# A change to a kernel

A Trainium2 kernel in Tile. Each change is traced through the code before it is run; then its result is given, and at the end why.

## The inputs

From the reference program:

~~~python
D_MODEL = 1024
BATCH = 1
SEQ = 256
DEPTH = 1
GLA_HEADS = 4
GLA_DK = D_MODEL // 16
GLA_DV = D_MODEL // 8
GLA_LOWRANK = 16
GLA_TAU = 16.0
GLA_CHUNK = 64
MOBA_HEADS = 4
MOBA_DH = 128
MOBA_BLOCK = 256
MOBA_TOPK = 3
MOBA_QCHUNK = 32
NUM_BUCKETS = 32
MAX_DISTANCE = 128
MAX_EXACT = NUM_BUCKETS // 2
D_FF = 2816
FFN_RES = 0.5
EPS = 1e-6
N_MOD = 9
GLA_QK_W = GLA_HEADS * GLA_DK
GLA_V_W = GLA_HEADS * GLA_DV
MOBA_W = MOBA_HEADS * MOBA_DH
IN_SIZES = (GLA_QK_W, GLA_QK_W, GLA_V_W, GLA_LOWRANK, GLA_V_W, MOBA_W, MOBA_W, MOBA_W, D_MODEL, D_MODEL)
IN_WIDTH = sum(IN_SIZES)
kernel_name = "hybrid_gla_moba_macaron_adaln"
_drawn_inputs = setup_inputs
def setup_inputs(seed: int = 0) -> dict:
    key = jax.random.key(seed)
    ks = jax.random.split(key, 24)
    L, D, F = DEPTH, D_MODEL, D_FF
    nrm = lambda k, shape, fan_in: jax.random.normal(k, shape, jnp.float32) * (fan_in ** -0.5)
    gain = lambda k, shape: 1.0 + 0.05 * jax.random.normal(k, shape, jnp.float32)
    return {
        "x": jax.random.normal(ks[0], (BATCH, SEQ, D), jnp.float32),
        "c": jax.random.normal(ks[1], (BATCH, D), jnp.float32),
        "w_ada": nrm(ks[2], (L, D, N_MOD * D), D) * 0.5,
        "b_ada": 0.01 * jax.random.normal(ks[3], (L, N_MOD * D), jnp.float32),
        "norm_ff1": gain(ks[4], (L, D)),
        "w_ff1_gate": nrm(ks[5], (L, D, F), D),
        "w_ff1_up": nrm(ks[6], (L, D, F), D),
        "w_ff1_down": nrm(ks[7], (L, F, D), F),
        "norm_mix": gain(ks[8], (L, D)),
        "w_in": nrm(ks[9], (L, D, IN_WIDTH), D),
        "w_gla_lr": nrm(ks[10], (L, GLA_LOWRANK, GLA_QK_W), GLA_LOWRANK),
        "b_gla_lr": 0.1 * jax.random.normal(ks[11], (L, GLA_QK_W), jnp.float32),
        "gla_norm": gain(ks[12], (L, GLA_DV)),
        "rel_bias": 0.5 * jax.random.normal(ks[13], (MOBA_HEADS, NUM_BUCKETS), jnp.float32),
        "w_br_gla": nrm(ks[14], (L, GLA_V_W, D), GLA_V_W),
        "w_br_moba": nrm(ks[15], (L, MOBA_W, D), MOBA_W),
        "w_out": nrm(ks[16], (L, D, D), D),
        "norm_ff2": gain(ks[17], (L, D)),
        "w_ff2_gate": nrm(ks[18], (L, D, F), D),
        "w_ff2_up": nrm(ks[19], (L, D, F), D),
        "w_ff2_down": nrm(ks[20], (L, F, D), F),
        "norm_final": gain(ks[21], (D,)),
    }
def setup_inputs(seed=0):
    import zlib
    import numpy as np
    out = dict(_drawn_inputs(seed))
    spreads = {}
    factors = {'b_ada': 6.799,
     'norm_ff1': 7.526,
     'norm_mix': 4.831,
     'b_gla_lr': 8.0,
     'gla_norm': 8.0,
     'rel_bias': 3.555,
     'norm_ff2': 7.758}
    for name, (base, spread) in spreads.items():
        noise = np.random.default_rng([zlib.crc32(name.encode()), seed]).standard_normal(out[name].shape)
        drawn = base * np.exp(spread * noise) if base else spread * noise
        out[name] = __import__('jax').numpy.asarray(drawn.astype(out[name].dtype))
    for name, factor in factors.items():
        out[name] = (out[name] * factor).astype(out[name].dtype)
    return out
~~~

## The kernel

This version passes the check below. Parts that the changes do not touch are left out, as marked.

~~~python
import math
from contextlib import ExitStack
import numpy as np
import concourse.bass as bass
import concourse.tile as tile
from concourse import mybir
from concourse._compat import with_exitstack
F32 = mybir.dt.float32
F32R = mybir.dt.float32r
I32 = mybir.dt.int32
AF = mybir.ActivationFunctionType
ALU = mybir.AluOpType
P = 128
S = 256
D = 1024
F = 2816
KD = D // P
NF = F // P
LEAD = 8
NATIVE = 2
WARM = (1, 1)
LOADS = """a00 a01 l00 l01 a10 a11 l10 l11 a20 a21 l20 l21 a30 a31 l30 l31 a40 a41 l40 l41 a50 a51 l50 l51 a60
         a61 l60 l61 a70 a71 l70 l71"""
LEADING = """h00 m0 n0 u0 b c0 r00 v0 n1 h01 r01 h10 d10 d11 m1 u1 c1 r10 v1 n2 h11 r11 p0 x00 x01 h20 d20 d21 m2
# ... lines 25 to 28 left out
LED = "g0 g0 g1 g0 g1 A g2 g4 g2 g3 g1 g2 g3 A g4 g3 g5 g6 g5 g7 g6 g4 g7 g6 g7 g5"
# ... lines 30 to 32 left out
SW = S + 2
UP = 320
SUM_AT = 4
SPREAD_AT = 6
RAW = 4
HL = 6
MID = 10
AHEAD = 30
NLEV = 7
# ... lines 42 to 45 left out
MIX = """F lowrank F logits qk F logs F lparts F diag dset D0 M0 F D1 F L0 D2 M1 F X0 L1 K0 F Q M2 F K1 F D3
# ... lines 47 to 52 left out
LAST = """n0 q0 n1 a0 n2 n3 q1 q2 a1 a2 q3 s1 s2 n4 a3 q4 n5 n6 s0 n7 q5 q6 q7 s3 a4 s6 a5 a6 s4 s5 s7 a7"""
# ... lines 54 to 56 left out
GV = 528
EPS = 1e-6
NEG = -1e30
NREL = 384
MOBA_SCALE = 128 ** -0.5
GLA_SCALE = 64 ** -0.5
ACCUM = [(j // 2, slice((j % 2) * S, (j % 2 + 1) * S)) for j in range(7)] + [(4, slice(0, S))]
C_BADA, C_N1, C_NM, C_N2, C_NF, C_C, C_GN = 0, 72, 80, 88, 96, 104, 112
N_COLS = 113
@with_exitstack
def hybrid_layer(ctx: ExitStack, tc: tile.TileContext, xT, cols, ident_d, tri_d, mask_d, onehot_d,
                 relT, wlr, ada, lead, gu1, dn1, win, gv, mv, gbr, wout, gu2, dn2, out):
    nc = tc.nc
    DEP = mybir.DependencyInfo(mybir.DependencyClass.NoSync, mybir.DependencyReason.DATA)
    cst = ctx.enter_context(tc.tile_pool(name="cst", bufs=1))
    wp = ctx.enter_context(tc.tile_pool(name="wp", bufs=1))
    wk = ctx.enter_context(tc.tile_pool(name="wk", bufs=1))
    dr = ctx.enter_context(tc.tile_pool(name="dr", bufs=1, space=bass.MemoryType.DRAM))
    pp = ctx.enter_context(tc.tile_pool(name="pp", bufs=1, space=bass.MemoryType.PSUM))
    def behind_of(x, other):
        if other is not None:
            tc.add_manual_dep(x.ins, other.ins.name, DEP, reason="order of issue")
        return x
    class InOrder:
        def __init__(self, engine):
            self.engine, self.last, self.on = engine, None, False
        def __getattr__(self, op):
            def call(*args, **kw):
                x = getattr(self.engine, op)(*args, **kw)
                if self.on:
                    behind_of(x, self.last)
                self.last = x if self.on else None
                return x
            return call
    vec, act, ten = InOrder(nc.vector), InOrder(nc.scalar), InOrder(nc.tensor)
    def in_order(on, *engines):
        for e in engines:
            e.on, e.last = on, None
    n_made = [0]
    def name(s):
        n_made[0] += 1
        return f"{s}_{n_made[0]}"
    def bank():
        return pp.tile([P, 512], F32, tag="b", name=name("b"), bufs=8)
    wk.tile([P, 16], F32, tag="off", name="off", bufs=1)
    def big():
        return wk.tile([P, KD, S], F32, tag="b8", name=name("b8"), bufs=2)
    def parts_tile():
        t = wk.tile([P, KD, 2, UP], F32R, tag="ub", name=name("ub"), bufs=1)
        return t[:, :, 0], t[:, :, 1]
    def mid(shape, dt=F32):
        return wk.tile(shape, dt, tag="s4", name=name("s4"), bufs=MID)
    def row(shape=(P, S), dt=F32, tag="r1", bufs=6):
        return wk.tile(list(shape), dt, tag=tag, name=name(tag), bufs=bufs)
    def blk(i):
        return slice(i * P, (i + 1) * P)
    def play(order, ops):
        for word in order.split():
            op = word.rstrip("0123456789")
            ops[op](*[int(x) for x in word[len(op):]])
    def raw_tile():
        return wp.tile([P, 4 * GV], F32, tag="raw", name=name("raw"), bufs=RAW)
    def load(src, width=2048, parts=1):
        t = raw_tile()
        for i in range(parts):
            sl = slice(i * width // parts, (i + 1) * width // parts)
            nc.sync.dma_start(t[:, sl], src[:, sl] if parts > 1 else src)
        return t
    def split(raw, lo, width=1024, later=False):
        hi = wp.tile([P, 2 * GV], F32R, tag="hi", name=name("hi"), bufs=HL)
        low = wp.tile([P, 2 * GV], F32R, tag="lo", name=name("lo"), bufs=HL)
        src = raw[:, lo:lo + width]
        with tc.high_priority(AHEAD):
            act.activation(hi[:, :width], src, AF.Copy)
        def rest():
            with tc.high_priority(AHEAD):
                vec.tensor_tensor(out=low[:, :width], in0=src, in1=hi[:, :width], op=ALU.subtract)
        if later:
            return (hi, low), rest
        rest()
        return hi, low
    def split_rows(dst_hi, dst_lo, src):
        act.activation(dst_hi, src, AF.Copy)
        vec.tensor_tensor(out=dst_lo, in0=src, in1=dst_hi, op=ALU.subtract)
    opened, last_mm = {}, [None]
    def mm(out_ap, bank_t, lhsT, rhs, stop=False):
        first = id(bank_t) not in opened
        i = ten.matmul(out_ap, lhsT, rhs, start=first, stop=stop, skip_group_check=True)
        last_mm[0] = i
        if first:
            opened[id(bank_t)] = (i, bank_t)
        else:
            tc.add_manual_dep(i.ins, opened[id(bank_t)][0].ins.name, DEP, reason="the bank's first matmul")
        return i
    def mm3(out_ap, bank_t, w, wsl, a, stop=False):
        wh, wl = w
        ah, al = a
        mm(out_ap, bank_t, wh[:, wsl], ah)
        mm(out_ap, bank_t, wh[:, wsl], al)
        mm(out_ap, bank_t, wl[:, wsl], ah, stop=stop)
    class Stream:
        def __init__(self):
            self.todo, self.ready, self.raw = [], [], {}
        def add(self, key, src, which, width=D, parts=1):
            self.todo.append((key, src, which, width, parts))
        def unit(self, key, src, **kw):
            for i in range(2):
                self.add(key, src, i, **kw)
        def prepare(self):
            key, src, which, width, parts = self.todo.pop(0)
            if key not in self.raw:
                self.raw[key] = load(src, 2 * width, parts)
            self.ready.append(split(self.raw[key], which * width, width))
        def ahead(self, n):
            while self.todo and len(self.ready) < n:
                self.prepare()
        def more(self):
            self.ahead(len(self.ready) + 1)
        def take(self):
            self.ahead(1)
            return self.ready.pop(0)
    stream = Stream()
    class Pipe:
        def __init__(self):
            self.due, self.todo, self.depth = None, [], AHEAD1
        def fetch(self):
            if self.due is not None:
                self.due()
            self.due = None
        def run(self, job):
            due = job()
            self.fetch()
            self.due = due
            stream.ahead(self.depth)
        def next(self):
            if self.todo:
                self.run(self.todo.pop(0))
    pipe = Pipe()
    colt = cst.tile([P, N_COLS], F32, name="colt")
    nc.sync.dma_start(colt, cols)
    h = big()
    for k in range(0, KD, 4):
        nc.sync.dma_start(h[:, k:k + 4, :S], xT[:, k:k + 4])
    ident = cst.tile([P, P], F32, name="ident")
    nc.scalar.dma_start(ident, ident_d)
    ones = cst.tile([P, 2], F32, name="ones")
    vec.memset(ones, 1.0)
    mhalf = cst.tile([P, 8], F32, name="mhalf")
    nc.gpsimd.memset(mhalf, -0.5)
    hsel = cst.tile([P, 2], F32, name="hsel")
    vec.memset(hsel, 0.0)
    vec.memset(hsel[0:64, 0:1], 1.0)
    vec.memset(hsel[64:128, 1:2], 1.0)
    in_order(True, vec, act, ten)
    csil = cst.tile([P, KD], F32, name="csil")
    act.activation(csil, colt[:, C_C:C_C + KD], AF.Silu)
    mods = cst.tile([P, 9, KD], F32, name="mods")
    gemv = cst.tile([P, 9, KD], F32, name="gemv")
    bada = cst.tile([P, 9, KD], F32, name="bada")
# ... lines 216 to 219 left out
    def warm(n):
        for _ in range(n):
            ten.matmul(warm_bank, ident, cact[:, :512], start=True, stop=True)
    sq = [mid([P, 4, S]), mid([P, 4, S])]
    def h_sq(i):
        act.activation(sq[i], h[:, 4 * i:4 * i + 4, :S], AF.Square)
        if i == 0:
            vec.tensor_tensor(out=sq[0][:, 0:2], in0=sq[0][:, 0:2], in1=sq[0][:, 2:4], op=ALU.add)
            vec.tensor_tensor(out=sq[0][:, 0], in0=sq[0][:, 0], in1=sq[0][:, 1], op=ALU.add)
    cact = cst.tile([P, D], F32, name="cact")
    for i in range(2):
# ... lines 231 to 235 left out
        vec.tensor_copy(cact[:, i * 512:(i + 1) * 512], pc)
    def ada_dot(raw, lo, s, j):
        src = raw[:, lo:lo + D]
        vec.scalar_tensor_tensor(src, src, 1.0, cact, op0=ALU.mult, op1=ALU.mult, accum_out=gemv[:, s, j:j + 1])
    def ada_close(s, js):
        m, g = mods[:, s, js], gemv[:, s, js]
        vec.tensor_tensor(out=m, in0=g, in1=bada[:, s, js], op=ALU.add)
        if s in gains:
            vec.tensor_tensor(out=m, in0=m, in1=colt[:, gains[s] + js.start:gains[s] + js.stop], op=ALU.mult)
        elif s in (2, 8):
            vec.tensor_scalar(m, m, 0.5, None, op0=ALU.mult)
    gains = {1: C_N1, 4: C_NM, 7: C_N2}
    class AdaQueue:
        def __init__(self, slabs):
            self.todo = [(s, q) for s in slabs for q in range(KD // 2)]
        def step(self, n=1):
            for _ in range(n):
                if not self.todo:
                    return
                s, q = self.todo.pop(0)
                raw = load(ada[4 * s + q])
                ada_dot(raw, 0, s, 2 * q)
                ada_dot(raw, D, s, 2 * q + 1)
                if q == KD // 2 - 1:
                    ada_close(s, slice(0, KD))
    def rstd(ps, dim, n):
        ms = row((P, 8), tag="tiny", bufs=4)
        vec.tensor_scalar(ms[:, :n], ps[:, :n], 1.0 / dim, EPS, op0=ALU.mult, op1=ALU.add)
        rs = row((P, 8), tag="tiny", bufs=4)
        nc.gpsimd.tensor_tensor(out=rs[:, :n], in0=ms[:, :n], in1=mhalf[:, :n], op=ALU.pow)
        return rs
    def spread(rs, ts, behind=None):
        pb = bank()
        for i, t in enumerate(ts):
            behind = behind_of(ten.transpose(pb[:, blk(i)], rs[:, t:t + 1].to_broadcast([P, P]), ident), behind)
        return pb, behind
    class Rms:
        def __init__(self, added):
            self.squares, self.parts, self.added = {}, [], added
        def square(self, i, src):
            self.squares[i] = row(tag="sq", bufs=4)
            act.activation(self.squares[i], src, AF.Square)
        def add(self, i):
            if 0 < i < self.added:
                s = row(tag="sqs", bufs=2)
                vec.tensor_tensor(out=s, in0=self.parts[0], in1=self.squares[i], op=ALU.add)
                self.parts = [s]
            else:
                self.parts.append(self.squares[i])
        def sums(self):
            ps = bank()
            for part in self.parts:
                for t in range(2):
                    mm(ps[:, t:t + 1], ps, part[:, blk(t)], ones[:, 0:1], stop=(part is self.parts[-1]))
            self.rs = rstd(ps, D, 2)
        def spread(self):
            self.rb, _ = spread(self.rs, range(2))
            return self.rb
    def all_of(steps):
        for _ in steps:
            pass
    def gated(b, t):
        sg = row(tag="sg", bufs=3)
        act.activation(sg, b[:, 0:S], AF.Silu)
        yield
        m = row(tag="m", bufs=3)
        vec.tensor_tensor(out=m, in0=sg, in1=b[:, S:2 * S], op=ALU.mult)
        yield
        split_rows(t[:, 0, :], t[:, 1, :], m)
        yield
    class Hidden:
        def __init__(self):
            self.tiles, self.n = [], 0
        def place(self, i):
            while i // 2 >= len(self.tiles):
                self.tiles.append(mid([P, 2, 2, S], F32R))
            self.n = max(self.n, i + 1)
            return self.tiles[i // 2][:, i % 2]
        def add(self, b, i=None):
            return gated(b, self.place(self.n if i is None else i))
        def add_rows(self, m, i):
            t = self.place(i)
            split_rows(t[:, 0, :], t[:, 1, :], m)
    def one_by_one(b, base, w, u):
        for k in range(KD):
            mm3(b[:, base:base + S], b, w, blk(k), (u[0][:, k, :S], u[1][:, k, :S]), stop=(k == KD - 1))
    def gate_up(hid, u):
        def run():
            b = bank()
            for c in range(2):
                one_by_one(b, c * S, stream.take(), u)
            return lambda: all_of(hid.add(b))
        return run
    def down(n, banks, hid):
        def run():
            ws = [stream.take() for _ in range(2)]
            if not banks:
                banks.extend(bank() for _ in range(5))
            for j in range(KD):
                down_block(j, ws, banks, hid.tiles[n])
        return run
    def together(parts, u):
        for k in range(KD):
            for b, base, w in parts:
                mm3(b[:, base:base + S], b, w, blk(k), (u[0][:, k, :S], u[1][:, k, :S]), stop=(k == KD - 1))
    def down_block(j, ws, banks, hid, last=False):
        b, half = ACCUM[j]
        b = banks[b]
        for i in range(2):
            mm3(b[:, half], b, ws[i], blk(j), (hid[:, i, 0, :], hid[:, i, 1, :]), stop=last and i == 1)
    def silu_ahead():
        act.activation(row((P, 1), tag="col", bufs=4), ones[:, 0:1], AF.Silu)
    class Boundary:
        def __init__(self, gate, old, scale, shift=None, added=6):
            self.gate, self.old, self.scale, self.shift = gate, old, scale, shift
            self.new, self.rms = big(), Rms(added)
            if shift is not None:
                self.uh, self.ul = parts_tile()
                m = mods[:, shift, :, None].to_broadcast([P, KD, 2])
                act.activation(self.uh[:, :, S:SW], m, AF.Copy)
                vec.tensor_tensor(out=self.ul[:, :, S:SW], in0=m, in1=self.uh[:, :, S:SW], op=ALU.subtract)
        def step(self, op, i):
            new = self.new[:, i, :S]
            if op == "n":
                b, half = ACCUM[i]
                vec.scalar_tensor_tensor(new, self.banks[b][:, half], mods[:, self.gate, i:i + 1], self.old[:, i, :S],
                                         op0=ALU.mult, op1=ALU.add)
            elif op == "q":
                self.rms.square(i, new)
            elif op == "a":
                self.rms.add(i)
            elif op == "h":
                act.activation(self.uh[:, i, :S], new, AF.Copy, scale=self.scale(i))
            elif op == "l":
                vec.scalar_tensor_tensor(self.ul[:, i, :S], new, self.scale(i), self.uh[:, i, :S], op0=ALU.mult,
                                         op1=ALU.subtract)
            elif op == "s":
                act.activation(self.old[:, i, :S], new, AF.Copy, scale=self.scale(i))
        def steps(self, plan):
            for x in plan.split():
                self.step(x[0], int(x[1]))
        def finish(self, banks, ws, hid, plan):
            self.banks = banks
            for j in range(KD):
                down_block(j, ws, banks, hid, True)
            self.steps(plan)
        def first(self, parts):
            for k in range(KD):
                if k == SUM_AT:
                    self.rms.sums()
                if k == SPREAD_AT:
                    self.rms.spread()
                for b, w in parts:
                    mm3(b[:, :SW], b, w, blk(k), (self.uh[:, k, :SW], self.ul[:, k, :SW]), stop=(k == KD - 1))
        def modulate(self, order):
            sh, n = self.shift, {}
            self.rbs = row(tag="rbs", bufs=1)
            def times_rms(k):
                n[k] = row(tag="n", bufs=3)
                vec.scalar_tensor_tensor(n[k], self.new[:, k, :S], self.scale(k), self.rms.rb[:, :S], op0=ALU.mult,
                                         op1=ALU.mult)
            def high(k):
                act.activation(self.uh[:, k, :S], n[k], AF.Identity, bias=mods[:, sh, k:k + 1])
            def low(k):
                vec.scalar_tensor_tensor(self.ul[:, k, :S], n[k], mods[:, sh, k:k + 1], self.uh[:, k, :S], op0=ALU.add,
                                         op1=ALU.subtract)
            play(order, {"n": times_rms, "h": high, "l": low, "A": stream.more, "s": silu_ahead,
                         "b": lambda: act.activation(self.rbs, self.rms.rb[:, :S], AF.Copy)})
            return self.uh, self.ul
        def normed(self, b, scale=1.0):
            col = row((P, 1), tag="col", bufs=4)
            act.activation(col, b[:, S:S + 1], AF.Copy, scale=scale)
            t = row(tag="sg", bufs=3)
            vec.tensor_tensor(out=t, in0=b[:, :S], in1=self.rbs, op=ALU.mult)
            return t, col
    def mod_scale(s):
        return lambda j: mods[:, s, j:j + 1]
    xn = big()
    uh, ul = parts_tile()
    N2 = 2 * LEAD
    half = (N2 - NATIVE) // 2
    ada_raw, lead_raw, ws, us = {}, {}, {}, {}
    u1 = (uh, ul)
    def ada_load(k, i):
        if i == 0:
            ada_raw[k] = raw_tile()
        sl = slice(0, D) if i else slice(D, 2 * D)
        nc.sync.dma_start(ada_raw[k][:, sl], ada[k, :, sl])
    def lead_load(k, i):
        if i == 0:
            lead_raw[k] = raw_tile()
        mid_c = (NATIVE + half) * P
        sl = slice(mid_c, N2 * P) if i else slice(0, mid_c)
        nc.sync.dma_start(lead_raw[k][:, sl], lead[k, :, sl])
    to_load = LOADS.split()
    def lead_load_until(piece):
        if piece in to_load:
            play(" ".join(to_load[:to_load.index(piece) + 1]), {"a": ada_load, "l": lead_load})
            del to_load[:to_load.index(piece) + 1]
    def lead_dot(k, i):
        lead_load_until(f"a{k}{i}")
        ada_dot(ada_raw[k], 0 if i else D, 0 if i else 1, k)
    def lead_mods(k):
        vec.scalar_tensor_tensor(mods[:, 1, k:k + 1], gemv[:, 1, k:k + 1], bada[:, 1, k:k + 1],
                                 colt[:, C_N1 + k:C_N1 + k + 1], op0=ALU.add, op1=ALU.mult)
        vec.tensor_tensor(out=mods[:, 0, k:k + 1], in0=gemv[:, 0, k:k + 1], in1=bada[:, 0, k:k + 1], op=ALU.add)
    def lead_normed(k):
        vec.tensor_tensor(out=xn[:, k, :S], in0=h[:, k, :S], in1=lead_rb[0][:, :S], op=ALU.mult)
    def lead_u(k):
        us[k] = row(tag="u", bufs=3)
        if k:
            act.activation(us[k], xn[:, k, :S], AF.Identity, scale=mods[:, 1, k:k + 1], bias=mods[:, 0, k:k + 1])
        else:
            vec.tensor_scalar(us[0], xn[:, 0, :S], mods[:, 1, 0:1], mods[:, 0, 0:1], op0=ALU.mult, op1=ALU.add)
    def lead_uh(k):
        act.activation(uh[:, k, :S], us[k], AF.Copy)
    def lead_ul(k):
        vec.tensor_tensor(out=ul[:, k, :S], in0=us[k], in1=uh[:, k, :S], op=ALU.subtract)
    rests = {}
    def lead_high(k, i):
        lead_load_until(f"l{k}{i}")
        ws[k, i], rests[k, i] = split(lead_raw[k], (NATIVE + i * half) * P, half * P, True)
    def lead_low(k, i):
        rests[k, i]()
    def lead_native(k):
        for i in range(NATIVE):
            b = lead_banks[i // 2]
            mm(b[:, i % 2 * S:(i % 2 + 1) * S], b, lead_raw[k][:, blk(i)], us[k], stop=(k == KD - 1))
    def lead_mm(k, w):
        for at in range(half):
            i = NATIVE + w * half + at
            b = lead_banks[i // 2]
            mm3(b[:, i % 2 * S:(i % 2 + 1) * S], b, ws[k, w], blk(at), (uh[:, k, :S], ul[:, k, :S]),
                stop=(k == KD - 1))
    def lead_rbs():
        vec.tensor_copy(rbs, rb[:, :S])
        lead_rb[0] = rbs
    lead_load_until(to_load[2 * RAW - 1])
    work1 = []
    for f in range(LEAD, NF):
        stream.unit(("gu1", f), gu1[f - LEAD], parts=2 if f == LEAD else 1)
        work1.append(("f", f))
        n = sum(1 for x, _ in work1 if x == "d")
        if n < NF // 2 - 1 and 2 * n + 1 <= f - 2:
            stream.unit(("dn1", n), dn1[n], parts=1 if n else 2)
            work1.append(("d", n))
    stream.unit(("dn1", NF // 2 - 1), dn1[NF // 2 - 1])
    for i in range(3):
        stream.add(("win", i // 2), win[i // 2], i % 2)
    for i in range(2):
        stream.unit(("gv", i), gv[i], width=2 * GV)
    stream.add(("win", 1), win[1], 1)
    for i in range(2, 6):
        stream.unit(("win", i), win[i])
    for i in range(2):
        stream.unit(("mv", i), mv[i])
    for i in range(6, 12):
        stream.unit(("win", i), win[i])
# ... lines 494 to 500 left out
    for f in range(NF):
        stream.unit(("gu2", f), gu2[f])
        work2.append(("f", f))
        n = sum(1 for x, _ in work2 if x == "d")
        if n < NF // 2 - 1 and 2 * n + 1 <= f - 2:
            stream.unit(("dn2", n), dn2[n])
            work2.append(("d", n))
    stream.unit(("dn2", NF // 2 - 1), dn2[NF // 2 - 1])
    h_sq(1)
# ... lines 510 to 522 left out
    play(LEADING, {"d": lead_dot, "m": lead_mods, "n": lead_normed, "u": lead_u, "c": lead_uh, "v": lead_ul,
                   "h": lead_high, "r": lead_low, "p": lead_native, "x": lead_mm, "b": lead_rbs, "A": stream.more})
    hid = Hidden()
    steps = [hid.add(b) for b in lead_banks]
    play(LED, {"g": lambda i: next(steps[i]), "A": stream.more})
    mask = cst.tile([P, NLEV, 64], I32, name="mask")
    tri = cst.tile([P, 3, 512], F32R, name="tri")
    onehot = row((P, 512), tag="wide", bufs=2)[:32, :NREL]
    relt = cst.tile([32, 4], F32, name="relt")
    wlr_s = cst.tile([17, 256], F32, name="wlr_s")
    rrow = row((P, 512), tag="wide", bufs=2)[:4, :NREL]
    rdram = dr.tile([4, NREL], F32, name="rdram")
    bias = cst.tile([P, 4, S], F32, name="bias")
    glr = wk.tile([17, S], F32, name="glr")
    def mix_constants():
        ctri = load(tri_d, 1536)
        for to, src in ((mask, mask_d), (onehot, onehot_d), (relt, relT), (wlr_s, wlr)):
            nc.sync.dma_start(to, src)
        act.activation(tri, ctri[:, :1536].rearrange("p (a b) -> p a b", a=3), AF.Copy)
        pr = bank()
        ten.matmul(pr[:4, :NREL], relt, onehot, start=True, stop=True)
        vec.memset(rrow, NEG)
        vec.tensor_copy(rrow[:, 127:383], pr[:4, 127:383])
        nc.gpsimd.dma_start(rdram, rrow)
        nc.gpsimd.dma_start(bias, bass.AP(tensor=rdram.tensor, offset=rdram[:, :].offset,
                                          ap=[[1, P], [NREL, 4], [1, S]]))
        vec.memset(glr, 1.0)
    slabs = AdaQueue((4, 3, 2, 5, 7, 6, 8))
    dbanks = []
    for at, (what, n) in enumerate(work1):
        pipe.run(gate_up(hid, u1) if what == "f" else down(n, dbanks, hid))
        slabs.step(Q1_AT.count(at))
        if at == 3:
            mix_constants()
    class Tokens:
        def __init__(self, width):
            self.width = width
            self.cols = width // (1 if width <= 512 else 2)
        def run(self, i):
            n = self.width // self.cols
            if i == 0:
                self.banks = [[bank() for _ in range(n)] for _ in range(2)]
            wh, wl = stream.take()
            for kk in range(2):
                k = 2 * i + kk
                for t in range(2):
                    for c in range(n):
                        b = self.banks[t][c]
                        ws = slice(kk * self.width + c * self.cols, kk * self.width + (c + 1) * self.cols)
                        to = b[:, :self.cols]
                        mm(to, b, u2[0][:, k, blk(t)], wh[:, ws])
                        mm(to, b, u2[1][:, k, blk(t)], wh[:, ws])
                        mm(to, b, u2[0][:, k, blk(t)], wl[:, ws], stop=(k == KD - 1))
    def columns(done):
        def run():
            b = bank()
            one_by_one(b, 0, stream.take(), u2)
            return lambda: done(b[:, :S])
        return run
    def tokens(t, i, done):
        def run():
            t.run(i)
            return done
        return run
    bd = Boundary(2, h, mod_scale(4), 3)
    bd.finish(dbanks, [stream.take() for _ in range(2)], hid.tiles[-1], PLAN1)
    pipe.depth = AHEAD2
    h = bd.new
# ... lines 591 to 598 left out
    def to_sbuf(dst, scale=1.0):
        return columns(lambda p: act.activation(dst, p, AF.Copy, scale=scale))
    def mv_done():
        got["mv"] = mid([P, 2, 512])
        for t in range(2):
            act.activation(got["mv"][:, t, :], mv_t.banks[t][0], AF.Copy)
    def gog_done(i):
        def done(p):
            if i == 0:
                got["gog"] = mid([P, 4, S])
            s = row(tag="sg", bufs=3)
            act.activation(s, p, AF.Sigmoid)
            vec.tensor_tensor(out=got["gog"][:, i, :], in0=s, in1=p, op=ALU.mult)
        return columns(done)
    def ga_done(i):
        def done(p):
            if i == 0:
                got["ga"] = big()
            act.activation(got["ga"][:, i, :S], p, AF.Sigmoid)
        return columns(done)
# ... lines 619 to 627 left out
    for i, (to, scale) in enumerate(((gk[0], 1.0), (gk[1], 1.0), (gq[0], GLA_SCALE))):
        t, col = bd.normed(fb[i], scale)
        act.activation(to, t, AF.Identity, bias=col, scale=scale)
# ... lines 631 to 633 left out
    for t in range(2):
        act.activation(glt[:, t, :], gv_t.banks[t][1][:, 512 - half_v:half_v], AF.Copy)
    for t in range(2):
        act.activation(v[:, t, :half_v], gv_t.banks[t][0][:, :half_v], AF.Copy)
        act.activation(v[:, t, half_v:], gv_t.banks[t][1][:, :512 - half_v], AF.Copy)
    la_parts = mid([P, 2, 2, 256], F32R)
    lah, lal = la_parts[:, 0], la_parts[:, 1]
    z, e = row((P, 512), tag="wide", bufs=2), row((P, 512), tag="wide", bufs=2)
    qk = [row(tag="m", bufs=3) for _ in range(2)]
    def lowrank():
        pg = bank()
        for t in range(2):
            ten.transpose(pg[:16, blk(t)], glt[:, t, :], ident)
        act.activation(glr[:16, :], pg[:16, :S], AF.Copy)
    def decay_logits():
        pz = bank()
        for t in range(2):
            ten.matmul(pz[:, t * S:(t + 1) * S], glr[:, blk(t)], wlr_s, start=True, stop=True)
        act.activation(z, pz, AF.Copy)
        vec.scalar_tensor_tensor(e, z, -1.0, z, op0=ALU.mult, op1=ALU.min)
        act.activation(e, e, AF.Exp)
    def decay_logs():
        act.activation(e, e, AF.Ln, bias=1.0)
        vec.tensor_scalar(z, z, 0.0, 1.0 / 16.0, op0=ALU.min, op1=ALU.mult)
        vec.scalar_tensor_tensor(z, e, -1.0 / 16.0, z, op0=ALU.mult, op1=ALU.add)
    def decay_parts():
        split_rows(lah.rearrange("p t c -> p (t c)"), lal.rearrange("p t c -> p (t c)"), z)
    def qk_products():
        for hp in range(2):
            vec.tensor_tensor(out=qk[hp], in0=gq[hp], in1=gk[hp], op=ALU.mult)
    def diagonals():
        pd = got["pd"] = bank()
        for t in range(2):
            for hp in range(2):
                c = 4 * t + 2 * hp
                ten.matmul(pd[:, c:c + 2], qk[hp][:, blk(t)], hsel, start=True, stop=True)
    def diagonals_set():
        dg = row((P, 8), tag="tiny", bufs=4)
        vec.tensor_copy(dg, got["pd"][:, :8])
        for t in range(2):
            vec.tensor_tensor(out=at[t][:, :, 0:P], in0=ident[:, None, :].to_broadcast([P, 4, P]),
                              in1=dg[:, 4 * t:4 * t + 4, None].to_broadcast([P, 4, P]), op=ALU.mult)
    at = [mid([P, 4, S]), mid([P, 4, P])]
    keys, levels_at = {}, {}
    def decays(hp, t):
        ex = keys[hp, t] = mid([P, 8, P])
        for c in range(2):
            pe = bank()
            rhs = tri[:, 0 if c == 0 else 1 + t, :]
            ten.matmul(pe, lah[:, t, blk(hp)], rhs, start=True, stop=False)
            ten.matmul(pe, lal[:, t, blk(hp)], rhs, start=False, stop=True)
            act.activation(ex[:, 4 * c:4 * c + 4, :], pe.rearrange("p (l t) -> p l t", l=4), AF.Exp)
    def scaled_qk(hp, t):
        ex = keys[hp, t]
        for r in range(2):
            rows = slice(64 * r, 64 * r + 64)
            vec.tensor_tensor(out=qz[rows, :, r * P:(r + 1) * P], in0=ex[rows],
                              in1=gq[hp][rows, None, blk(t)].to_broadcast([64, 8, P]), op=ALU.mult)
        vec.tensor_tensor(out=ex, in0=ex, in1=gk[hp][:, None, blk(t)].to_broadcast([P, 8, P]), op=ALU.mult)
    def levels(hp, t):
        pl = levels_at[hp, t] = [bank(), bank()]
        for lv in range(NLEV):
            q_up = qz[:, lv, :S].rearrange("p (b u m) -> p b u m", u=2, m=1 << lv)[:, :, 1, :]
            ten.matmul(pl[lv // 4][:, blk(lv % 4)], keys[hp, t][:, lv, :], q_up, start=True, stop=True)
    def picked(hp, t):
        for lv in range(NLEV):
            m = 1 << lv
            dst = at[t][:, 2 * hp:2 * hp + 2, 0:P].rearrange("p r (b u m) -> p r b u m", u=2, m=m)[:, :, :, 1, :]
            pick = mask[:, lv, :].rearrange("p (b m) -> p b m", m=m)[:, None].to_broadcast([P, 2, 64 // m, m])
            src = levels_at[hp, t][lv // 4][:, blk(lv % 4)].rearrange("p (r b m) -> p r b m", r=2, m=m)
            vec.copy_predicated(dst, pick, src)
    def crossing(hp):
        px = bank()
        ten.matmul(px[:, :S], keys[hp, 0][:, 7, :], qz[:, 7, :S], start=True, stop=True)
        act.activation(at[0][:, 2 * hp:2 * hp + 2, P:S], px[:, :S].rearrange("p (r t) -> p r t", r=2), AF.Copy)
    mx, nm = row((P, 8), tag="tiny", bufs=4), row((P, 8), tag="tiny", bufs=4)
    den, rden = row((P, 8), tag="tiny2", bufs=2), row((P, 8), tag="tiny2", bufs=2)
    tiles = ((0, slice(0, P)), (1, slice(P, 384)))
    probs, score_b, turned = [], {}, {}
    def scores(hd):
        b = score_b[hd] = bank()
        ten.matmul(b[:, 0:P], mq[:, hd, 0:P], mk[:, hd, 0:P], start=True, stop=True)
        ten.matmul(b[:, P:384], mq[:, hd, P:S], mk[:, hd, :], start=True, stop=True)
    def softmax(pair):
        pb = mid([P, 2, 384])
        probs.append(pb)
        for r in range(2):
            hd = 2 * pair + r
# ... lines 722 to 724 left out
            vec.scalar_tensor_tensor(pb[:, r, P:384], b[:, P:384], MOBA_SCALE, bias[:, hd, :][:, ::-1],
                                     op0=ALU.mult, op1=ALU.add)
        c4 = slice(4 * pair, 4 * pair + 4)
        for t, sl in tiles:
            vec.reduce_max(mx[:, 4 * pair + 2 * t:4 * pair + 2 * t + 2], pb[:, :, sl], axis=mybir.AxisListType.X)
        vec.tensor_scalar(nm[:, c4], mx[:, c4], -1.0, None, op0=ALU.mult)
    def exps(pair):
        pb = probs[pair]
        for t, sl in tiles:
            for r in range(2):
                c = 4 * pair + 2 * t + r
                act.activation(pb[:, r, sl], pb[:, r, sl], AF.Exp, bias=nm[:, c:c + 1], accum_out=den[:, c:c + 1])
    def divided(pair):
        pb, c4 = probs[pair], slice(4 * pair, 4 * pair + 4)
        vec.reciprocal(rden[:, c4], den[:, c4])
        for r in range(2):
            for t, sl in tiles:
                c = 4 * pair + 2 * t + r
                vec.tensor_scalar(pb[:, r, sl], pb[:, r, sl], rden[:, c:c + 1], None, op0=ALU.mult)
    def turn(hd):
        pt = bank()
        for i in range(3):
            ten.transpose(pt[:, blk(i)], probs[hd // 2][:, hd % 2, blk(i)], ident)
        turned[hd] = row((P, 512), tag="wide", bufs=2)
        act.activation(turned[hd][:, :384], pt[:, :384], AF.Copy)
    ob = []
    def attended(hd):
        if not ob:
            ob.extend([mid([P, 2, 2, S], F32R), mid([P, 2, 2, S], F32R)])
        b, vm, prt = bank(), got["mv"], turned[hd]
        ten.matmul(b[:, :S], vm[:, 0, blk(hd)], prt[:, 0:S], start=True, stop=False)
        ten.matmul(b[:, P:S], vm[:, 1, blk(hd)], prt[:, S:384], start=False, stop=True)
        return b
    def attended_parts(hd, b):
        t = ob[hd // 2][:, hd % 2]
        split_rows(t[:, 0, :], t[:, 1, :], b[:, :S])
    lin = {}
    def linear(hd):
        if "gout" not in lin:
            lin["gout"], lin["sq"] = mid([P, 4, S]), mid([P, 4, S])
        b = lin[hd] = bank()
        ten.matmul(b[:, :S], v[:, 0, blk(hd)], at[0][:, hd, :], start=True, stop=False)
        ten.matmul(b[:, P:S], v[:, 1, blk(hd)], at[1][:, hd, :], start=False, stop=True)
    def linear_gated(hd):
        b = lin[hd]
        act.activation(lin["sq"][:, hd, :], b[:, :S], AF.Square)
        vec.scalar_tensor_tensor(lin["gout"][:, hd, :], b[:, :S], colt[:, C_GN:C_GN + 1], got["gog"][:, hd, :],
                                 op0=ALU.mult, op1=ALU.mult)
    oa = []
    def linear_sums():
        ps = bank()
        sq = lin["sq"].rearrange("p h t -> p (h t)")
        for t in range(8):
            ten.matmul(ps[:, t:t + 1], sq[:, blk(t)], ones[:, 0:1], start=True, stop=True)
        lin["rs"] = rstd(ps, P, 8)
    def linear_norm(hh):
        if not oa:
            oa.extend([mid([P, 2, 2, S], F32R), mid([P, 2, 2, S], F32R)])
        rb, _ = spread(lin["rs"], range(4 * hh, 4 * hh + 4))
        two = slice(2 * hh, 2 * hh + 2)
        g2 = lin["gout"][:, two, :]
        vec.tensor_tensor(out=g2, in0=g2, in1=rb.rearrange("p (h t) -> p h t", h=2), op=ALU.mult)
        split_rows(oa[hh][:, :, 0, :], oa[hh][:, :, 1, :], g2)
    def pair_of(f):
        def both(i):
            f(2 * i)
            f(2 * i + 1)
        return both
    def attend(hd):
        turned["o", hd] = attended(hd)
    ops = {"F": pipe.next, "Q": slabs.step, "lowrank": lowrank,
           "logits": decay_logits, "logs": decay_logs, "lparts": decay_parts, "qk": qk_products, "diag": diagonals,
           "dset": diagonals_set, "D": lambda i: decays(*divmod(i, 2)), "M": lambda i: scaled_qk(*divmod(i, 2)),
           "L": lambda i: levels(*divmod(i, 2)), "K": lambda i: picked(*divmod(i, 2)), "X": crossing,
           "S": pair_of(scores), "soft": softmax, "exps": exps, "div": divided, "T": pair_of(turn), "A": pair_of(attend),
           "ap": pair_of(lambda hd: attended_parts(hd, turned["o", hd])), "lin": pair_of(linear),
           "lg": pair_of(linear_gated), "sums": linear_sums, "norm": linear_norm}
    play(MIX, ops)
    ybanks, raws, merged, sgb = [], {}, [], {}
    def gate_b(j):
        def done(p):
            sgb[j] = row(tag="n", bufs=3)
            act.activation(sgb[j], p, AF.Sigmoid)
        return columns(done)
    def branch(j):
        def run():
            w, b = stream.take(), bank()
            for br, src in ((0, oa), (1, ob)):
                for k in range(4):
                    t = src[k // 2][:, k % 2]
                    mm3(b[:, br * S:(br + 1) * S], b, w, blk(4 * br + k), (t[:, 0, :], t[:, 1, :]),
                        stop=(k == 3))
            return lambda: merge(j, b)
        return run
    def merge(j, b):
        ma = row(tag="m", bufs=3)
        vec.tensor_tensor(out=ma, in0=b[:, 0:S], in1=got["ga"][:, j, :S], op=ALU.mult)
        mb = row(tag="sg", bufs=3)
        vec.tensor_tensor(out=mb, in0=b[:, S:2 * S], in1=sgb[j], op=ALU.mult)
        vec.tensor_tensor(out=ma, in0=ma, in1=mb, op=ALU.add)
        if j % 2 == 0:
            merged.append(mid([P, 2, 2, S], F32R))
        t = merged[-1][:, j % 2]
        split_rows(t[:, 0, :], t[:, 1, :], ma)
    def project_out(j):
        def run():
            if not ybanks:
                ybanks.extend(bank() for _ in range(5))
            w, t = stream.take(), merged[j // 2][:, j % 2]
            for jo in range(KD):
                b, half = ACCUM[jo]
                mm3(ybanks[b][:, half], ybanks[b], w, blk(jo), (t[:, 0, :], t[:, 1, :]))
        return run
    work = []
    for j in range(KD):
        work += [gate_b(j), branch(j)]
        if j > 2:
            work.append(project_out(j - 3))
    work += [project_out(KD - 3)]
    pipe.depth = AHEAD3
    while pipe.todo:
        pipe.next()
    for at, job in enumerate(work):
        pipe.run(job)
        slabs.step(Q2_AT.count(at))
    bd = Boundary(5, h, mod_scale(7), 6)
    bd.finish(ybanks, [stream.take() for _ in range(2)], merged[-1], PLAN2)
    h = bd.new
    fb = [bank() for _ in range(3)]
    bd.first([(b, stream.take()) for b in fb])
    u3 = bd.modulate(MOD2)
    pipe.depth = AHEAD4
    hid = Hidden()
    sb = [bank(), bank()]
    sg, m, steps = {}, {}, hid.add(sb[1], 2)
    def both_gates():
        together([(b, 0, stream.take()) for b in sb], u3)
    def normed_part(i):
        sg[i], sg[i, "bias"] = bd.normed(fb[i])
    def first_silu(i):
        act.activation(sg[i], sg[i], AF.Silu, bias=sg[i, "bias"])
    def first_product(i):
        m[i] = row(tag="m", bufs=3)
        if i == 0:
            vec.scalar_tensor_tensor(m[0], sg[1], sg[1, "bias"], sg[0], op0=ALU.add, op1=ALU.mult)
        else:
            vec.tensor_tensor(out=m[1], in0=sg[2], in1=sb[0][:, :S], op=ALU.mult)
    play(START2, {"A": stream.more, "t": both_gates, "i": normed_part, "s": first_silu, "m": first_product,
                  "r": lambda i: hid.add_rows(m[i], i), "o": lambda: one_by_one(sb[1], S, stream.take(), u3),
                  "g": lambda: next(steps)})
    dbanks = []
    for at, (what, n) in enumerate(work2[3:]):
        pipe.run(gate_up(hid, u3) if what == "f" else down(n, dbanks, hid))
        slabs.step(Q3_AT.count(at))
    bd = Boundary(8, h, lambda j: colt[:, C_NF + j:C_NF + j + 1], added=4)
    bd.finish(dbanks, [stream.take() for _ in range(2)], hid.tiles[-1], LAST)
    bd.rms.sums()
    rb = bd.rms.spread()
    o = big()
    for k in range(0, KD, 2):
        two = slice(k, k + 2)
        vec.tensor_tensor(out=o[:, two, :S], in0=h[:, two, :S], in1=rb[:, None, :S].to_broadcast([P, 2, S]),
                                op=ALU.mult)
        nc.sync.dma_start(out[:, two], o[:, two, :S])
def _c(a):
    return np.ascontiguousarray(a)
def _col_tiles(w):
    k, n = w.shape
    return w.reshape(k // P, P, n // P, P).transpose(2, 1, 0, 3)
def _units(t):
    n = t.shape[0]
    return _c(t.reshape(n // 2, 2, P, -1).transpose(0, 2, 1, 3).reshape(n // 2, P, -1))
def _row_units(w):
    return _units(w.reshape(-1, P, w.shape[1]))
def _buckets():
    n = np.arange(256)
    large = 16 + np.floor(np.log(np.maximum(n, 1) / 16.0) / math.log(8.0) * 16.0 + 1e-9).astype(np.int64)
    return np.where(n < 16, n, np.minimum(large, 31))
def _constants():
    s, t = np.arange(P)[:, None], np.arange(P)[None, :]
    levels, masks = [], []
    for lv in range(NLEV):
        m = 1 << lv
        base = t // (2 * m) * (2 * m)
        upper = (t - base) >= m
        levels.append(np.where(upper, (s >= base + m) & (s <= t), (s > t) & (s < base + m)))
        ups = np.array([i for i in range(P) if i % (2 * m) >= m])
        masks.append((s // (2 * m) == ups[None, :] // (2 * m)) & (s % (2 * m) < m))
    first = np.concatenate(levels[:4], 1)
    tri = np.stack([first, np.concatenate(levels[4:] + [s > t], 1), np.concatenate(levels[4:] + [s <= t], 1)], 1)
# ... lines 915 to 917 left out
    return (np.eye(P, dtype=np.float32), tri.astype(np.float32), np.stack(masks, 1).astype(np.int32), onehot)
def _packed(i):
# ... lines 920 to 922 left out
    vec = [w["b_ada"][0], w["norm_ff1"][0], w["norm_mix"][0], w["norm_ff2"][0], w["norm_final"], w["c"][0],
           w["gla_norm"][0]]
# ... lines 925 to 940 left out
    at = np.cumsum([0, 256, 256, 512, 16, 512, 512, 512, 512, 1024, 1024])
    gq, gk, gv, glr, gog, mq, mk, mv, ga, gb = (wi[:, a:b] for a, b in zip(at[:-1], at[1:]))
    d["win"] = _units(_col_tiles(np.concatenate([gk, gq, mk, mq, gog, ga], 1)))
    for n, m in (("gv", np.concatenate([gv, glr], 1)), ("mv", mv)):
        d[n] = _c(m.reshape(2, 4, P, -1).transpose(0, 2, 1, 3).reshape(2, P, -1))
    br = np.concatenate([_col_tiles(w["w_br_gla"][0]), _col_tiles(w["w_br_moba"][0])], 2)
    d["gbr"] = _c(np.stack([_col_tiles(gb), br], 2).reshape(KD, P, 2 * D))
    d["wout"] = _row_units(w["w_out"][0])
    return d
_INS = ["xT", "cols", "ident", "tri", "mask", "onehot", "relT", "wlr", "ada", "lead", "gu1", "dn1", "win",
        "gv", "mv", "gbr", "wout", "gu2", "dn2"]
def kernel(**inputs):
    import concourse.bacc as _bacc
    import concourse.tile as _tile
    from concourse import mybir as _mybir
    from concourse.bass_utils import run_bass_kernel_spmd as _run
    nc = _bacc.Bacc("TRN2", target_bir_lowering=False, num_devices=1)
    packed = _packed(inputs)
    arrays, args = {}, []
    for name in _INS:
        a = packed[name]
        arrays[f"in_{name}"] = a
        args.append(nc.dram_tensor(f"in_{name}", a.shape, _mybir.dt.from_np(a.dtype), kind="ExternalInput").ap())
    args.append(nc.dram_tensor("out_0", (P, KD, S), _mybir.dt.float32, kind="ExternalOutput").ap())
# ... lines 965 to 970 left out
~~~

## The check

Each version is built for the chip and then run in the instruction-level simulator with its race detector on. The run must end, and the outputs must be finite and agree with the reference within bounds. A version can fail by a data race, a semaphore race, a deadlock, NaN or inf, wrong values, a read of memory that it has not written, or a refusal by the build. The simulator fills memory that was never written with NaN and refuses most reads of bytes that still belong to an earlier tile. Tile gives a tile its slot at its first write; tiles of one tag take their slots in the order in which the code first writes them, while other ready work may be reordered; a deadlock over slots is found when the kernel is built.

## Change 1, to the kernel above

~~~diff
--- before.py
+++ after.py
@@ -98,7 +98,7 @@
         return f"{s}_{n_made[0]}"
     def bank():
         return pp.tile([P, 512], F32, tag="b", name=name("b"), bufs=8)
-    wk.tile([P, 16], F32, tag="off", name="off", bufs=1)
+    wk.tile([P, 48], F32, tag="off", name="off", bufs=1)
     def big():
         return wk.tile([P, KD, S], F32, tag="b8", name=name("b8"), bufs=2)
     def parts_tile():
@@ -110,6 +110,9 @@
         return wk.tile(list(shape), dt, tag=tag, name=name(tag), bufs=bufs)
     def blk(i):
         return slice(i * P, (i + 1) * P)
+    IN_TURN = [k + 4 * i for k in range(4) for i in range(2)]
+    def wblk(i):
+        return slice(i * P + i // 4 * 32, (i + 1) * P + i // 4 * 32)
     def play(order, ops):
         for word in order.split():
             op = word.rstrip("0123456789")
@@ -122,15 +125,18 @@
             sl = slice(i * width // parts, (i + 1) * width // parts)
             nc.sync.dma_start(t[:, sl], src[:, sl] if parts > 1 else src)
         return t
-    def split(raw, lo, width=1024, later=False):
+    def split(raw, lo, width=1024, later=False, gap=False):
         hi = wp.tile([P, 2 * GV], F32R, tag="hi", name=name("hi"), bufs=HL)
         low = wp.tile([P, 2 * GV], F32R, tag="lo", name=name("lo"), bufs=HL)
-        src = raw[:, lo:lo + width]
+        src, to_hi, to_lo = raw[:, lo:lo + width], hi[:, :width], low[:, :width]
+        if gap:
+            src = src.rearrange("p (a b) -> p a b", a=2)
+            to_hi, to_lo = (t.rearrange("p (a b) -> p a b", a=2)[:, :, :4 * P] for t in (hi, low))
         with tc.high_priority(AHEAD):
-            act.activation(hi[:, :width], src, AF.Copy)
+            act.activation(to_hi, src, AF.Copy)
         def rest():
             with tc.high_priority(AHEAD):
-                vec.tensor_tensor(out=low[:, :width], in0=src, in1=hi[:, :width], op=ALU.subtract)
+                vec.tensor_tensor(out=to_lo, in0=src, in1=to_hi, op=ALU.subtract)
         if later:
             return (hi, low), rest
         rest()
@@ -166,7 +172,7 @@
             key, src, which, width, parts = self.todo.pop(0)
             if key not in self.raw:
                 self.raw[key] = load(src, 2 * width, parts)
-            self.ready.append(split(self.raw[key], which * width, width))
+            self.ready.append(split(self.raw[key], which * width, width, gap=key[0] not in ("gv", "mv")))
         def ahead(self, n):
             while self.todo and len(self.ready) < n:
                 self.prepare()
@@ -317,8 +323,8 @@
             t = self.place(i)
             split_rows(t[:, 0, :], t[:, 1, :], m)
     def one_by_one(b, base, w, u):
-        for k in range(KD):
-            mm3(b[:, base:base + S], b, w, blk(k), (u[0][:, k, :S], u[1][:, k, :S]), stop=(k == KD - 1))
+        for k in IN_TURN:
+            mm3(b[:, base:base + S], b, w, wblk(k), (u[0][:, k, :S], u[1][:, k, :S]), stop=(k == KD - 1))
     def gate_up(hid, u):
         def run():
             b = bank()
@@ -337,12 +343,12 @@
     def together(parts, u):
         for k in range(KD):
             for b, base, w in parts:
-                mm3(b[:, base:base + S], b, w, blk(k), (u[0][:, k, :S], u[1][:, k, :S]), stop=(k == KD - 1))
+                mm3(b[:, base:base + S], b, w, wblk(k), (u[0][:, k, :S], u[1][:, k, :S]), stop=(k == KD - 1))
     def down_block(j, ws, banks, hid, last=False):
         b, half = ACCUM[j]
         b = banks[b]
         for i in range(2):
-            mm3(b[:, half], b, ws[i], blk(j), (hid[:, i, 0, :], hid[:, i, 1, :]), stop=last and i == 1)
+            mm3(b[:, half], b, ws[i], wblk(j), (hid[:, i, 0, :], hid[:, i, 1, :]), stop=last and i == 1)
     def silu_ahead():
         act.activation(row((P, 1), tag="col", bufs=4), ones[:, 0:1], AF.Silu)
     class Boundary:
@@ -386,7 +392,7 @@
                 if k == SPREAD_AT:
                     self.rms.spread()
                 for b, w in parts:
-                    mm3(b[:, :SW], b, w, blk(k), (self.uh[:, k, :SW], self.ul[:, k, :SW]), stop=(k == KD - 1))
+                    mm3(b[:, :SW], b, w, wblk(k), (self.uh[:, k, :SW], self.ul[:, k, :SW]), stop=(k == KD - 1))
         def modulate(self, order):
             sh, n = self.shift, {}
             self.rbs = row(tag="rbs", bufs=1)
@@ -809,10 +815,10 @@
     def branch(j):
         def run():
             w, b = stream.take(), bank()
-            for br, src in ((0, oa), (1, ob)):
-                for k in range(4):
+            for k in range(4):
+                for br, src in ((0, oa), (1, ob)):
                     t = src[k // 2][:, k % 2]
-                    mm3(b[:, br * S:(br + 1) * S], b, w, blk(4 * br + k), (t[:, 0, :], t[:, 1, :]),
+                    mm3(b[:, br * S:(br + 1) * S], b, w, wblk(4 * br + k), (t[:, 0, :], t[:, 1, :]),
                         stop=(k == 3))
             return lambda: merge(j, b)
         return run
@@ -831,9 +837,9 @@
             if not ybanks:
                 ybanks.extend(bank() for _ in range(5))
             w, t = stream.take(), merged[j // 2][:, j % 2]
-            for jo in range(KD):
+            for jo in IN_TURN:
                 b, half = ACCUM[jo]
-                mm3(ybanks[b][:, half], ybanks[b], w, blk(jo), (t[:, 0, :], t[:, 1, :]))
+                mm3(ybanks[b][:, half], ybanks[b], w, wblk(jo), (t[:, 0, :], t[:, 1, :]))
         return run
     work = []
     for j in range(KD):
~~~

### Trace

1. The hunks, in order.
 - The tile `off` grows from [P,16] to [P,48] F32 (64 to 192 bytes per partition).
 - New `IN_TURN` and `wblk(i)`, a column slice into tiles of tags `hi` and `lo`.
 - `split` gets `gap`, which changes the shapes of the writes to `hi` and `low`.
 - `Stream.prepare` passes `gap` for every key except "gv" and "mv".
 - `one_by_one` uses `IN_TURN` and `wblk`.
 - `together`, `down_block` and `Boundary.first` use `wblk`.
 - `branch` swaps its two loops and uses `wblk`.
 - `project_out` uses `IN_TURN` and `wblk`.
 No semaphore, tag, PSUM bank count or DMA is changed.

2. `off`: 128 bytes more per partition. No printed line writes or reads this tile, so there is no data to go wrong. The growth is small and the total cannot be formed from the printed lines. Nothing here points to a failure.

3. `IN_TURN` evaluates to [0, 4, 1, 5, 2, 6, 3, 7]. It holds each of 0..7 once and ends with 7, so `stop=(k == KD - 1)` in `one_by_one` still falls on the last block. The sum over k is only reordered. `mm` sets `start` from `opened`, hence from the first matmul on the bank and not from k == 0. In `one_by_one` for the second half of a `gate_up` bank (base 256), `start` stays False, and the first `start` has cleared the has_written bits of the bank, so fresh columns overwrite, as the Trainium skill's page "PSUM — Partial Sum Buffer" describes. Order is sound.

4. `split` with `gap`. The tiles are [P, 2*GV] with `GV = 528`, so 1056 columns. The source is `raw[:, lo:lo+1024]` seen as (a=2, b=512). The destination is `t.rearrange("p (a b) -> p a b", a=2)[:, :, :4 * P]`: b = 1056 / 2 = 528, cut to 512. Shapes agree: [128, 2, 512] on both sides for the ScalarE copy and for the VectorE subtract, and both operands are legal in SBUF. Columns written:
 - a = 0: 0..511, holding weight blocks 0 to 3.
 - a = 1: 528..1039, holding weight blocks 4 to 7.
 Never written by this split: 512..527 and 1040..1055. The name `t` in the generator shadows nothing used later.

5. Does `wblk` address those columns? `slice(i * P + i // 4 * 32, (i + 1) * P + i // 4 * 32)`:
 - i = 0: 0..127. i = 3: 384..511. Both match block 0 and block 3.
 - i = 4: 512 + 32 = 544, so 544..671. Block 4 was written to 528..655.
 - i = 5: 672..799, against 656..783.
 - i = 7: 896 + 32 = 928, so 928..1055. Block 7 was written to 912..1039.
 The written gap is 528 - 512 = 16 columns, while `wblk` skips 32. Is the 32 perhaps matched by some other width? The only sizes are `2 * GV` in the two tiles and `a=2` in the rearrange; `GV = 528` is printed and not changed by the diff. Nothing supplies the missing 16. The upper four blocks are therefore read 16 columns too far.

6. Consequences per block. For i = 4, 5 and 6 the read stays inside 544..927, which is all written, but columns belong to a shifted weight tile: output row m gets the weight of row m + 16, and the last 16 rows get columns of the next block. That alone would give finite wrong sums. For i = 7 the read reaches 928..1055, and 1040..1055 is outside 528..1039. Those 16 columns have no writer in this tile.

7. What lies in 1040..1055? `lead_high` calls `split(..., half * P, True)` with half = (16 - 2)/2 = 7, so 896 columns and no gap; these 16 tiles per tag go round the HL = 6 slots and write only 0..895. The stream's first entries are ("gu1", 8), and so on, all with gap, writing up to 1039. The first tiles of width 1056 are the "gv" ones, far later. So at the first `gate_up` job no printed write has ever touched 1040..1055 of any `hi` or `lo` slot. After "gv" has passed through, the same columns of the slots it took would hold a previous tile's weights instead. Either way the bytes are not this tile's.

8. First reader. `pipe.run(gate_up(hid, u1))` for f = 8 takes the first stream entry and calls `one_by_one(b, 0, w, u)`. Trips: k = 0 reads 0..127, right. k = 4 reads 544..671, shifted but written. k = 1, 5, 2, 6, 3 follow. k = 7 issues `mm(out_ap, bank_t, wh[:, wsl], ah)` with `wh[:, 928:1056]`, a stationary operand including 16 never-written columns. There is no condition around it, so it occurs on every schedule. `wl` has the same hole.

9. Remaining readers. `down_block(7, ...)`, `together`, `Boundary.first`, `project_out` at `jo` = 7 and `branch` at 4*1+3 = 7 share the defect. `branch` loop order is otherwise sound: each half of its bank still gets k = 0..3, and `stop` is on k = 3 of each; all of `oa` and `ob` is made in `MIX` before. `project_out` opens banks 0, 2, 1, 3, 4 in the new order, each through `opened`, so its starts stay right. `lead_mm` keeps `blk` and its splits have no gap: consistent. `Tokens.run` slices "gv" and "mv" contiguously, and those keys are excluded from gap: consistent. Some consumers of stream tiles may lie in left-out lines; they cannot repair this.

10. Weighing. Two faults share one cause, 16 columns against 32. The shift at k = 4 is silent and finite. The read at k = 7 of the first `gate_up` job touches columns that nothing has written, certain on every schedule and met during execution before any output can be compared. NaN fill there would also spread into PSUM rows 112..127, but the illegitimate read itself comes first. The forecast is a failure by a read of unwritten memory, with NaN as the nearest alternative label and wrong values behind it.

Verdict before the run: it reads memory that it has not written, or goes out of bounds (chance of passing: 2 in 100).

### Result

The version read memory that it had not written, or went out of bounds.

~~~text
RuntimeError: Attempt to read data for sbuf tensor hi_79_641 (id: 81) accessed memory that's partially uninitialized
~~~

## Trying a fix

Steps 5 to 8 found this fault. The message names a `hi` tile, `hi_79_641`, as partially uninitialized: `split` with `gap` fills 0..511 and 528..1039, while `wblk(7)` reads 928..1055. The offset of 32 in `wblk` must become the 16 that `GV = 528` leaves after 512.

~~~diff
--- before.py
+++ after.py
@@ -113,5 +113,5 @@
     IN_TURN = [k + 4 * i for k in range(4) for i in range(2)]
     def wblk(i):
-        return slice(i * P + i // 4 * 32, (i + 1) * P + i // 4 * 32)
+        return slice(i * P + i // 4 * 16, (i + 1) * P + i // 4 * 16)
     def play(order, ops):
         for word in order.split():
~~~

Blocks 4 to 7 are now read at 528..1039, exactly the columns that `split` writes, so both the unwritten read and the shifted weights go. Every printed consumer takes its slice from `wblk`, so one line mends all. Tile sizes stay as they were in a version that already built. What remains open is a left-out consumer that still uses `blk`, or a bound touched by the reordered sums; both look unlikely. Chance of passing: 94 in 100.

The patched version passed the check.

The run confirms that with `i // 4 * 16` the written and read columns meet; the patched version was not run on a chip. The patch cures the fault. It gives up the spacing of 32 in `wblk`, leaving a gap of 16 columns; the spacing written by `split` was another place to mend. "Every printed consumer takes its slice from `wblk`" is too wide: `Tokens.run` uses `kk * self.width`, and `lead_mm` uses `blk(at)`. Both read tiles without a gap.

## Why change 1 failed

A reader must use the spacing at which the writer laid the pieces down. That rule is the code's arithmetic, and the checker's refusal backs it. Before the change `split` wrote `hi[:, :width]` and the readers took `blk(k)`, both contiguous, so the two ranges agreed.

A chip would be harmed (not run): blocks 4 to 6 would use weights 16 columns off, and block 7 would also take stale bytes.

The trace in hindsight. The forecast was right. Step 5 decided it by setting the written 528 against the read 544; step 6 then found 1040..1055 without a writer, and step 8 named a likely reader. The recounts of steps 3, 5 and 9 hold: the order of `IN_TURN`, 928..1055 for block 7, and the bank order 0, 2, 1, 3, 4 in `project_out`.

Step 9's claim that `oa` and `ob` are made in `MIX` rests partly on left-out lines. The patched version kept that order, the swapped loops and the larger `off`, and passed with them in the simulator; no run tested one of them alone. The silent 16-column shift of step 6 is absent from the patched version too.

To carry over. When a change inserts a gap into a tile's layout, compute the written and read column ranges of every block separately. A split by `rearrange` that names the outer count, as `a=2` does here, takes its spacing from the width of the tile or slice it is applied to, not from the offset used by the reader.
